# A change to a kernel

A Trainium2 kernel in Tile. Each change is traced through the code before it is run; then its result is given, and at the end why.

## The inputs

From the reference program:

~~~python
D_MODEL = 1024
BATCH = 1
SEQ = 1024
DEPTH = 1
CHUNK = 64
BAND_CHUNKS = 9
ATTN_HEADS = 8
HEAD_DIM = 64
ATTN_WIDTH = ATTN_HEADS * HEAD_DIM
POOL_WINDOWS = (2, 4, 8, 16)
POOL_GROUPS = len(POOL_WINDOWS)
POOL_WIDTH = D_MODEL // 2
POOL_GROUP_DIM = POOL_WIDTH // POOL_GROUPS
MAX_REL_DIST = 256
N_REL = 2 * MAX_REL_DIST + 1
D_FF = 2816
CONV_WIDTH = 3
N_BRANCH = 2
IN_WIDTH = 3 * ATTN_WIDTH + POOL_WIDTH + N_BRANCH * D_MODEL
EPS = 1e-6
kernel_name = "hybrid_chunk_attn_pool_sandwich"
_drawn_inputs = setup_inputs
def setup_inputs(seed: int = 0) -> dict:
    key = jax.random.key(seed)
    ks = jax.random.split(key, 20)
    f32 = jnp.float32
    def nrm(k, shape, s):
        return jax.random.normal(k, shape, f32) * s
    return {
        "x": jax.random.normal(ks[0], (BATCH, SEQ, D_MODEL), f32),
        "norm_mix_pre": 1.0 + nrm(ks[1], (DEPTH, D_MODEL), 0.05),
        "w_in": nrm(ks[2], (DEPTH, D_MODEL, IN_WIDTH), D_MODEL ** -0.5),
        "b_gate": nrm(ks[3], (DEPTH, N_BRANCH * D_MODEL), 0.01),
        "rel_bias": nrm(ks[4], (DEPTH, ATTN_HEADS, N_REL), 0.1),
        "w_attn_out": nrm(ks[5], (DEPTH, ATTN_WIDTH, D_MODEL), ATTN_WIDTH ** -0.5),
        "w_pool_group": nrm(ks[6], (DEPTH, POOL_GROUPS, POOL_GROUP_DIM, POOL_GROUP_DIM), POOL_GROUP_DIM ** -0.5),
        "pool_scale": 1.0 + nrm(ks[7], (DEPTH, POOL_WIDTH), 0.1),
        "w_pool_out": nrm(ks[8], (DEPTH, POOL_WIDTH, D_MODEL), POOL_WIDTH ** -0.5),
        "w_o": nrm(ks[9], (DEPTH, D_MODEL, D_MODEL), D_MODEL ** -0.5),
        "norm_mix_post": 1.0 + nrm(ks[10], (DEPTH, D_MODEL), 0.05),
        "norm_ffn_pre": 1.0 + nrm(ks[11], (DEPTH, D_MODEL), 0.05),
        "w_up": nrm(ks[12], (DEPTH, D_MODEL, 2 * D_FF), D_MODEL ** -0.5),
        "conv_w": nrm(ks[13], (DEPTH, CONV_WIDTH, 2 * D_FF), CONV_WIDTH ** -0.5),
        "conv_b": nrm(ks[14], (DEPTH, 2 * D_FF), 0.01),
        "w_down": nrm(ks[15], (DEPTH, D_FF, D_MODEL), D_FF ** -0.5),
        "norm_ffn_post": 1.0 + nrm(ks[16], (DEPTH, D_MODEL), 0.05),
    }
def setup_inputs(seed=0):
    import zlib
    import numpy as np
    out = dict(_drawn_inputs(seed))
    spreads = {}
    factors = {'b_gate': 8.0, 'rel_bias': 6.42, 'conv_b': 7.049}
    for name, (base, spread) in spreads.items():
        noise = np.random.default_rng([zlib.crc32(name.encode()), seed]).standard_normal(out[name].shape)
        drawn = base * np.exp(spread * noise) if base else spread * noise
        out[name] = __import__('jax').numpy.asarray(drawn.astype(out[name].dtype))
    for name, factor in factors.items():
        out[name] = (out[name] * factor).astype(out[name].dtype)
    return out
~~~

## The kernel

This version passes the check below. Parts that the changes do not touch are left out, as marked.

~~~python
from contextlib import ExitStack, nullcontext
import numpy as np
import concourse.bass as bass
import concourse.tile as tile
from concourse import mybir
from concourse._compat import with_exitstack
from concourse.masks import make_identity
F32 = mybir.dt.float32
F32R = mybir.dt.float32r
AF = mybir.ActivationFunctionType
ALU = mybir.AluOpType
PSUM = bass.MemoryType.PSUM
DRAM = bass.MemoryType.DRAM
P = 128
S = 1024
D = 1024
H = 8
DH = 64
DFF = 2816
NG = DFF // P
POOL_WINDOWS = (2, 4, 8, 16)
EPS = 1e-6
C_BGATE = 0
C_PSCALE = 16
C_CB = 20
C_CW = 64
C_INV = 196
NCOL = 212
IN_PAIRS = (
# ... lines 30 to 36 left out
def trunk(ctx, tc, xn, xt, w_first, w_in, cols, gain_pre, bias, w_ao, w_pg, w_po, w_o, gains, w_up, w_dn, out):
    nc = tc.nc
    A, V, G = nc.scalar, nc.vector, nc.gpsimd
    def pool(st, name, bufs, **kw):
        if kw.get("space") is not DRAM:
            kw["reuse_waits"] = "tile"
        return st.enter_context(tc.tile_pool(name=name, bufs=bufs, **kw))
    const = pool(ctx, "const", 1)
    rawp = pool(ctx, "rawp", 6)
    wsp = pool(ctx, "wsp", 4)
    dram = ctx.enter_context(tc.tile_pool(name="dram", bufs=1, space=DRAM))
    q_d = dram.tile([4, 2, P, S], F32, name="q_d")
    k_d = dram.tile([4, 2, P, S], F32, name="k_d")
    v_d = dram.tile([4, 2, P, 1024], F32, name="v_d")
    u_d = dram.tile([4, P, S], F32, name="u_d")
    sig_d = dram.tile([16, P, S], F32, name="sig_d")
    tb_d = dram.tile([8, P, S], F32, name="tb_d")
    x1_d = dram.tile([8, P, D], F32, name="x1_d")
    g_d = dram.tile([NG, P, S], F32, name="g_d")
    c1_d = dram.tile([16, P, 512], F32, name="c1_d")
    e_d = dram.tile([2, 3, P, 512], F32, name="e_d")
    cv = const.tile([P, NCOL], F32, name="cv")
    ident = const.tile([P, P], F32, name="ident")
    def raw_tile(name):
        return rawp.tile([P, 2048], F32, tag="raw", name=name)
    def split(hi, lo, src, eng=None):
        r = A.copy(hi, src)
        (eng or V).tensor_tensor(lo, src, hi.bitcast(F32), ALU.subtract)
        return r
    def mm3(ps, wh, wl, xh, xl, start, stop):
        n = len(wh)
        for i in range(n):
            for p, (a, b) in enumerate(((wh, xh), (wh, xl), (wl, xh))):
                nc.tensor.matmul(
                    ps, a[i], b[i],
                    start=start and i == 0 and p == 0,
                    stop=stop and i == n - 1 and p == 2,
                    skip_group_check=True,
                )
    casts = []
    def split_w(src, name, eng=None, place=None):
        if place is not None:
            wt = place()
            wh, wl = wt[:, 0], wt[:, 1]
        else:
            wh = wsp.tile([P, 4, P], F32R, tag="wh", name=f"wh_{name}")
            wl = wsp.tile([P, 4, P], F32R, tag="wl", name=f"wl_{name}")
        casts.append(split(wh, wl, src, eng))
        return wh, wl
    def half_product(raw, X, psp, name, t, tag, evict, ns=1, ws=None, place=None, eng=None):
        w = raw.rearrange("p (f q k c) -> p f q k c", f=2, q=2, k=4)
        acc = [psp.tile([P, 512], F32, tag=tag, name=f"{name}_{f}{t}") for f in range(2)]
        ws = {} if ws is None else ws
        for n in range(ns):
            c = slice(n * 512 // ns, (n + 1) * 512 // ns)
            for i in range(2):
                for f in range(2):
# ... lines 94 to 96 left out
                    th, tl = X[i, t]
                    mm3(acc[f][:, c], [wh[:, k] for k in range(4)], [wl[:, k] for k in range(4)],
                        [th[:, k, c] for k in range(4)], [tl[:, k, c] for k in range(4)], i == 0, i == 1)
        for f in range(2):
            evict(f, t, acc[f], None)
    def operands(tp, q, X=None):
        X = X or {}
        T = {f"B{i + 1}{j + 1}": x for (i, j), x in X.items()}
        def sp(name, src, tag=None, cols=False):
            tag = tag or name
            hi = tp.tile([P, 4, 512], F32R, tag=f"{tag}h", name=f"{name}h")
            lo = tp.tile([P, 4, 512], F32R, tag=f"{tag}l", name=f"{name}l")
            for c in range(2):
                s = (slice(None), slice(None), slice(256 * c, 256 * c + 256)) if cols else (
                    slice(None), slice(2 * c, 2 * c + 2))
                split(hi[s], lo[s], src[s], G if name in () else None)
            T[name] = (hi, lo)
            return hi, lo
        def sub(o, a, b, eng):
            for c in range(2):
                s = slice(2 * c, 2 * c + 2)
                eng.tensor_tensor(o[:, s], a[:, s], b[:, s], ALU.subtract)
        b11, b12, b21, b22 = q[0, 0], q[0, 1], q[1, 0], q[1, 1]
        def quadrant(i, j):
            X[i, j] = sp(f"B{i + 1}{j + 1}", q[i, j], "T4" if (i, j) == (0, 1) else None, True)
        def rest():
            sub(b11, b12, b11, V)
            sp("T1", b11)
            sub(b12, b22, b12, V)
            sub(b11, b22, b11, V)
            sp("T2", b11)
            sp("T3", b12)
            sub(b21, b21, b11, V)
            sp("T4", b21)
            return T
        return X, quadrant, rest
    class Pair:
        def __init__(self, raw, T, psp, tmp, name, evict, np_=6, eng=G):
            self.early, self.seed, self.eng, self.split, self.tags = False, False, eng, {}, "mm"
            self.weights(raw)
            self.T, self.psp, self.tmp, self.name, self.evict, self.np_ = T, psp, tmp, name, evict, np_
        def weights(self, raw):
            if raw is None:
                return
            w = raw.rearrange("p (f q k c) -> p f q k c", f=2, q=2, k=4)
            self.w11, self.w12, self.w21, self.w22 = w[:, 0, 0], w[:, 0, 1], w[:, 1, 0], w[:, 1, 1]
        def st(self, n):
            return self.tmp.tile([P, 4, P], F32, tag="S", name=f"{n}_{self.name}", bufs=4)
        def pt(self, n):
            return self.tmp.tile([P, 512], F32, tag="pp", name=f"{n}_{self.name}", bufs=self.np_)
        def bank(self, n):
            return self.psp.tile([P, 512], F32, tag=n, name=f"{n}_{self.name}")
        def prep(self, n, wsrc):
            self.split[n] = split_w(wsrc, f"{n}_{self.name}")
        def prod(self, ps, wsrc, tn, start, n):
            if n not in self.split:
                self.prep(n, wsrc)
            wh, wl = self.split.pop(n)
            th, tl = self.T[tn]
            mm3(ps, [wh[:, i] for i in range(4)], [wl[:, i] for i in range(4)],
                [th[:, i] for i in range(4)], [tl[:, i] for i in range(4)], start, True)
        def first(self):
            self.s1 = self.st("s1")
            self.eng.tensor_tensor(self.s1, self.w21, self.w22, ALU.add)
        def sums(self):
            self.s2, self.s4, self.s3 = self.st("s2"), self.st("s4"), self.st("s3")
            self.eng.tensor_tensor(self.s2, self.s1, self.w11, ALU.subtract)
            self.eng.tensor_tensor(self.s4, self.w12, self.s2, ALU.subtract)
            self.eng.tensor_tensor(self.s3, self.w11, self.w21, ALU.subtract)
        def p5(self):
            self.Y = self.bank("Y")
            self.c5 = self.pt("p5")
            self.prod(self.Y, self.s1, "T1", True, "5")
            if self.early and not self.seed:
                V.tensor_tensor(self.c5, self.Y, self.c1, ALU.add)
            else:
                A.copy(self.c5, self.Y)
        def begin(self, w, c1):
            self.early, self.c1 = True, c1
            if w is None:
                return
            w = w.rearrange("p (q k c) -> p q k c", q=2, k=4)
            self.w11, self.w12 = w[:, 0], w[:, 1]
        def p1(self):
            if self.early:
                self.X = self.bank(self.tags[0])
            else:
                self.X = self.bank("X")
                self.c1 = self.pt("p1")
            self.prod(self.X, self.w11, "B11", True, "1")
            A.copy(self.c1, self.X)
        def p2(self):
            Z = self.bank(self.tags[1] if self.early else "Z")
            self.prod(Z, self.w12, "B21", True, "2")
            self.evict(0, 0, Z, self.c1)
        def p6(self):
            self.u2 = self.pt("u2")
            if self.early:
                self.X = self.bank("X")
            if self.seed:
                A.copy(self.X, self.c1)
            self.prod(self.X, self.s2, "T2", self.early and not self.seed, "6")
            if self.early and not self.seed:
                V.tensor_tensor(self.u2, self.X, self.c1, ALU.add)
            else:
                A.copy(self.u2, self.X)
        def p3(self):
            self.prod(self.Y, self.s4, "B22", False, "3")
            self.evict(0, 1, self.Y, self.u2)
        def p7(self, last):
            self.prod(self.X, self.s3, "T3", False, "7")
            if last:
                self.c7 = self.pt("p7")
                A.copy(self.c7, self.X)
            self.evict(1, 1, self.X, self.c5)
        def p4(self, last):
            X, c = (self.bank("Z"), self.c7) if last else (self.X, self.c1 if self.early and not self.seed else None)
            self.prod(X, self.w22, "T4", last, "4")
            self.evict(1, 0, X, c)
    def run_pair(pair, after, hooks=(), begun=False):
        hooks = dict(hooks)
        def hook(n):
            if n in hooks:
                hooks[n]()
# ... lines 221 to 236 left out
    eps = const.tile([P, 1], F32, name="eps")
    G.memset(eps, EPS)
    def rstd_of(r, ssq, tmp, n, off=eps):
        v = tmp.tile([P, n], F32, tag="rs_v", name="rs_v")
        s = tmp.tile([P, n], F32, tag="rs_s", name="rs_s")
        a = tmp.tile([P, n], F32, tag="rs_a", name="rs_a")
# ... lines 243 to 246 left out
            V.scalar_tensor_tensor(a, r, r, v, ALU.mult, ALU.mult)
        else:
            V.tensor_tensor(a, r, r, ALU.mult)
            V.tensor_tensor(a, a, v, ALU.mult)
        V.tensor_scalar(a, a, -0.5, 1.5, ALU.mult, ALU.add)
        V.tensor_tensor(r, r, a, ALU.mult)
        return root
    def transpose_to(q, src, t, ps_tile, ev="AA"):
        js = slice((t % 4) * P, (t % 4) * P + P)
        for i in range(2):
            ps = ps_tile()
            for b in range(4):
                c = (4 * i + b) * P
                nc.tensor.transpose(ps[:, b * P:(b + 1) * P], src[:, c:c + P], ident)
            (A.copy if ev[i] == "A" else V.tensor_copy)(
                q[i, t // 4][:, :, js], ps.rearrange("p (k n) -> p k n", k=4))
    class Halves:
        def __init__(self, *parts):
            self.parts = parts
        def __getitem__(self, at):
            return self.parts[at[1] // 2][:, at[1] % 2]
    mx = [[], []]
    heads, last = {}, {}
    hdp = ExitStack()
    hd = pool(hdp, "heads", 1)
    def load_head(h):
        m, e = h // 2, h % 2
        qk = hd.tile([P, 2, S], F32R, tag=f"qk{e}", name=f"qk{h}")
        kl = hd.tile([P, S], F32R, tag=f"kl{e}", name=f"kl{h}")
        bt = hd.tile([P, 640], F32, tag=f"bt{e}", name=f"bt{h}")
        qs, kh = qk[:, 0], qk[:, 1]
        nc.sync.dma_start(qs.bitcast(F32), q_d[m].rearrange("i (r e) n -> (i r) e n", e=2)[:, e])
        ks = k_d[m].rearrange("i (r e) n -> (i r) e n", e=2)[:, e]
        nc.sync.dma_start(kh.bitcast(F32), ks)
        nc.sync.dma_start(kl[0:64].bitcast(F32), ks[64:128])
        nc.sync.dma_start(kl[64:128].bitcast(F32), ks[0:64])
        last["load"] = nc.sync.dma_start(bt, bias[h])
        heads[h] = qs, kh, kl, bt
    with ExitStack() as ph:
        Tp = pool(ph, "Tp1", 1)
        tmp = pool(ph, "tmp1", 2)
        psp = pool(ph, "ps1", 2, space=PSUM)
        raws = {}
        def load_win(pi):
            raws[pi] = raw_tile(f"win{pi}")
            nc.sync.dma_start(raws[pi], w_in[pi])
        def half_tile(name):
            return tmp.tile([P, 512], F32, tag="pp", bufs=6, name=name)
        def out_tile(f, dt=F32):
            return tmp.tile([P, 512], dt, tag="hl", name=f)
        def two(tag, name):
            return [Tp.tile([P, 4, 512], F32R, tag=tag + x, name=name + x) for x in "hl"]
        XR = [(hd.tile([P, 4, 512], F32R, tag=f"qk{i}", name=f"XRh{i}"),
               Halves(*[hd.tile([P, 2, 512], F32R, tag=f"{x}{i}", name=f"XRl{i}{x}") for x in ("kl", "bt")]))
              for i in range(2)]
        xts = []
        for n, tag in enumerate(("T1h", "T1l", "T2h", "T2l")):
            x2 = Tp.tile([P, 2, D], F32, tag=tag, name=f"x{n}")
            xts += [x2[:, 0], x2[:, 1]]
        sq = Tp.tile([P, D], F32, tag="B22h", name="sq")
        Tp.tile([P, D], F32, tag="B22l", name="b22l")
        wr = [raw_tile(f"wfirst{i}").rearrange("p (k n) -> p k n", k=4) for i in range(2)]
        q = {(i, j): raw_tile(f"xq{i}{j}").rearrange("p (k n) -> p k n", k=4)
             for j in range(2) for i in range(2)}
        for tag in "mYXZ":
            psp.tile([P, 512], F32, tag=tag, name=f"bank{tag}")
        gn = const.tile([P, 8], F32, name="gn")
        A.dma_start(gn, gain_pre)
        NP = len(IN_PAIRS)
        w12 = {}
        def load_w12(n):
            w12[n] = tmp.tile([P, 1024], F32, tag="o", bufs=4, name=f"w12_{n}")
            nc.sync.dma_start(w12[n], w_in[n][:, :1024])
        for c in (slice(0, 1), slice(1, 2), slice(2, 4)):
            nc.sync.dma_start(q[0, 0][:, c], xt[0, 0][:, c])
            nc.sync.dma_start(wr[0][:, c], w_first[0][:, c])
        for c in (slice(0, 2), slice(2, 4)):
            nc.sync.dma_start(q[1, 0][:, c], xt[1, 0][:, c])
            nc.sync.dma_start(wr[1][:, c], w_first[1][:, c])
        load_w12(4)
        for n in range(4):
            nc.sync.dma_start(xts[n], xn[n])
        nc.sync.dma_start(cv, cols)
        load_w12(5)
        nc.sync.dma_start(q[0, 1], xt[0, 1])
        load_w12(6)
        for n in range(4, 8):
            nc.sync.dma_start(xts[n], xn[n])
        load_w12(7)
        nc.sync.dma_start(q[1, 1], xt[1, 1])
        warm = const.tile([P, 1], F32, name="warm")
        G.memset(warm, 1.0)
        A.activation(warm, warm, AF.Sqrt)
        make_identity(nc, ident)
        def gain(i, k):
            return gn[:, 4 * i + k:4 * i + k + 1]
        def split_raw(i, k):
            hi, lo = XR[i]
            A.activation(hi[:, k], q[i, 0][:, k], AF.Identity, scale=gain(i, k))
            V.scalar_tensor_tensor(lo[:, k], q[i, 0][:, k], gain(i, k), hi[:, k].bitcast(F32),
                                   ALU.mult, ALU.subtract)
        def products(acc, i, k):
            place = None if i else lambda: Tp.tile([P, 2, 4, P], F32R, tag=("T3h", "T3l", "T4h", "T4l")[k], name="w0s")
            wh, wl = split_w(wr[i][:, k].rearrange("p (b c) -> p b c", b=4), f"first{i}{k}", None, place)
            th, tl = XR[i]
            for p, (w, x) in enumerate(((wh, th), (wh, tl), (wl, th))):
                for b in range(4):
                    nc.tensor.matmul(acc[b], w[:, b], x[:, k], start=k == p == 0,
                                     stop=k == 3 and p == 2, skip_group_check=True)
        ssq = tmp.tile([P, 8], F32, tag="ssq", name="ssq", bufs=1)
        rst = tmp.tile([P, 8], F32, tag="rst", name="rst", bufs=1)
        Rb = {}
        def scales(j):
            s = slice(4 * j, 4 * j + 4)
            for t in range(4 * j, 4 * j + 4):
                A.activation(sq, xts[t], AF.Square, accum_out=ssq[:, t:t + 1])
            return rstd_of(rst[:, s], ssq[:, s], tmp, 4)
        def spread(j):
            bc = tmp.tile([P, 4, P], F32, tag="S", name=f"bc{j}", bufs=4)
            V.tensor_copy(bc, rst[:, 4 * j:4 * j + 4].unsqueeze(2).to_broadcast([P, 4, P]))
            ps = psp.tile([P, 512], F32, tag="mX"[j == 0], name=f"rps{j}")
            for t in range(4):
                nc.tensor.transpose(ps[:, t * P:(t + 1) * P], bc[:, t], ident)
            Rb[j] = out_tile(f"R{j}") if j else tmp.tile([P, 512], F32, name="R0", bufs=1)
            A.copy(Rb[j], ps)
        def normalise(i, j):
            for k in range(4):
                x = q[i, j][:, k]
                V.scalar_tensor_tensor(x, x, gain(i, k), Rb[j], ALU.mult, ALU.mult)
        T = {"B11": XR[0], "B21": XR[1]}
        def operand(name, src):
            hi, lo = T[name] = two(name, name)
            for c in range(2):
                s = slice(2 * c, 2 * c + 2)
                split(hi[:, s], lo[:, s], src[:, s])
        def sub(o, a, b):
            for c in range(2):
                s = slice(2 * c, 2 * c + 2)
                V.tensor_tensor(o[:, s], a[:, s], b[:, s], ALU.subtract)
        def store_split(dst, src, eng, scale=None):
            d = tmp.tile([P, 2, 512], F32R, tag="o", bufs=4, name="hl")
            hi, lo = d[:, 0], d[:, 1]
            if scale is None:
                split(hi, lo, src)
            else:
                A.activation(hi, src, AF.Copy, scale=scale)
                V.scalar_tensor_tensor(lo, src, scale, hi.bitcast(F32), ALU.mult, ALU.subtract)
            eng.dma_start(dst.rearrange("a p n -> p a n"), d.bitcast(F32))
        vds = []
        def put(fb, f, t, d, src):
# ... lines 397 to 411 left out
        def evict_in(fb):
            def evict(f, t, ps, add):
                d = half_tile(f"d{fb[f]}_{t}")
                if add is not None:
                    V.tensor_tensor(d, ps, add, ALU.add)
                elif fb[f] < 16:
                    A.copy(d, ps)
                if (f, t, fb) == (1, 1, IN_PAIRS[-4]):
                    A.activation(warm, d[:, :1], AF.Exp, scale=0.0)
                put(fb, f, t, d, ps if add is None else d)
            return evict
        def values():
            for b, t, d in vds:
                pv = psp.tile([P, 512], F32, tag="m", name="vps")
                for i in range(4):
                    nc.tensor.transpose(pv[:, i * P:(i + 1) * P], d[:, i * P:(i + 1) * P], ident)
                pv = pv.rearrange("p (k h d) -> p k h d", k=4, h=2)
                vt = tmp.tile([P, 4, 2, 2, DH], F32R, tag="o", bufs=4, name="vt")
                split(vt[:, :, :, 0, :], vt[:, :, :, 1, :], pv)
                nc.sync.dma_start(v_d[b - 8, t], vt.bitcast(F32).rearrange("p k h a d -> p (k h a d)"))
            vds.clear()
        def pooled_load(m):
            u = tmp.tile([P, S], F32, tag="o", name=f"u{m}", bufs=4)
            nc.sync.dma_start(u, u_d[m])
            return u
        def pooled_path(m, u):
            w = POOL_WINDOWS[m]
            src = u
            step = 1
            while step < w:
                dst = tmp.tile([P, S], F32, tag="o", bufs=4, name=f"pl{m}_{step}")
                V.tensor_copy(dst[:, :step], src[:, :step])
                V.tensor_tensor(dst[:, step:], src[:, step:], src[:, :S - step], ALU.add)
                src = dst
                step *= 2
            e = w - 1
            V.tensor_tensor(src[:, :e], src[:, :e], cv[:, C_INV:C_INV + e], ALU.mult)
            V.tensor_tensor(src[:, :e], src[:, :e], u[:, :e], ALU.subtract)
            V.scalar_tensor_tensor(src[:, e:], src[:, e:], 1.0 / w, u[:, e:], ALU.mult, ALU.subtract)
            hi = tmp.tile([P, S], F32R, tag="o", bufs=4, name=f"pdh{m}")
            lo = tmp.tile([P, S], F32R, tag="o", bufs=4, name=f"pdl{m}")
            split(hi, lo, src)
            return m, hi, lo
        def pooled_out(m, hi, lo):
            wg = tmp.tile([P, P], F32, tag="S", bufs=4, name=f"wg{m}")
            nc.sync.dma_start(wg, w_pg[m])
            wgh = out_tile(f"wgh{m}", F32R)[:, :P]
            wgl = out_tile(f"wgl{m}", F32R)[:, :P]
            split(wgh, wgl, wg)
            for j in range(2):
                s = slice(512 * j, 512 * j + 512)
                ps = psp.tile([P, 512], F32, tag="m", name=f"mxp{m}")
                mm3(ps, [wgh], [wgl], [hi[:, s]], [lo[:, s]], True, True)
                mo = half_tile(f"mo{m}")
                A.activation(mo, ps, AF.Identity, scale=cv[:, C_PSCALE + m:C_PSCALE + m + 1])
                split(*(mx[x][m // 2][:, m % 2, s] for x in range(2)), mo)
        first_yb = []
        def split_yb(m):
            wr = tmp.tile([P, 4, P], F32, tag="S", name=f"wr_yb{m}", bufs=4)
            (G if m else nc.sync).dma_start(wr, w_po[m])
            first_yb.append(split_w(wr, f"yb{m}", V))
        pairs = []
        def begin(n):
            p = Pair(None, T, psp, tmp, f"i{n}", None, 6, V if n < 3 else G)
            p.begin(w12.get(n), half_tile(f"c1_{n}"))
            p.seed = True
            p.tags = ("XY", "YZ", "XZ", "Ym")[n - 4 if n < 6 else 2 + n % 2]
            def evict(f, t, ps, add):
                d = half_tile(f"d{IN_PAIRS[n][0]}_0")
                V.tensor_tensor(d, ps, add, ALU.add)
                V.tensor_tensor(d, d, Rb[0], ALU.mult)
                put(IN_PAIRS[n], 0, 0, d, d)
            p.evict = evict
            pairs.append(p)
            return p
        def keep_p1(n):
            A.dma_start(c1_d[n], pairs[n].c1)
        def turn(n):
            p = pairs[n]
            p.weights(raws[n])
            p.c1 = tmp.tile([P, 512], F32, tag="c1", name=f"c1b_{n}", bufs=1)
            nc.sync.dma_start(p.c1, c1_d[n])
            V.tensor_tensor(p.c1, p.c1, Rb[0], ALU.mult)
            p.evict = evict_in(IN_PAIRS[n])
            return p
        acc = [[psp.tile([P, 512], F32, tag=tag, name=f"first{i}{b}") for b, tag in enumerate(t)]
               for i, t in enumerate(("XXYY", "ZZmm"))]
        with tc.manual_schedule(engines={nc.scalar.engine}):
            for i in range(2):
                for k in range(4):
                    split_raw(i, k)
                    products(acc[i], i, k)
            for n in range(4):
                A.copy(begin(n).c1, acc[0][n])
            begin(4)
            pairs[4].prep("1", pairs[4].w11)
            pairs[4].prep("2", pairs[4].w12)
            for n in range(4):
                keep_p1(n)
            scales(0)
        pairs[4].p1()
        keep_p1(4)
        spread(0)
        pairs[4].p2()
        for n in range(4):
            pairs[n].evict(0, 0, acc[1][n], pairs[n].c1)
        load_win(0)
        load_win(1)
        extra = {
            5: (lambda: normalise(0, 0), lambda: scales(1)),
            6: (lambda: spread(1), lambda: normalise(0, 1)),
            7: (lambda: sub(q[0, 0], q[0, 1], q[0, 0]),),
            8: (lambda: operand("T1", q[0, 0]), lambda: normalise(1, 1)),
            9: (lambda: sub(q[0, 0], q[1, 1], q[0, 0]),),
            10: (lambda: operand("T2", q[0, 0]),),
            11: (lambda: operand("B22", q[1, 1]),),
            12: (lambda: normalise(1, 0), lambda: sub(q[0, 1], q[1, 1], q[0, 1])),
            13: (lambda: operand("T3", q[0, 1]),),
            14: (lambda: sub(q[1, 0], q[1, 0], q[0, 0]),),
        }
        for n in range(5, NP):
            if n + 3 < NP:
                load_w12(n + 3)
            p = begin(n)
            with tc.high_priority():
                p.prep("1", p.w11)
            p.p1()
            keep_p1(n)
            with tc.high_priority():
                p.prep("2", p.w12)
            p.p2()
            values()
            for x in extra.get(n, ()):
                x()
        values()
        pair, nxt, third = turn(0), turn(1), pairs[2]
        pair.first()
        pair.sums()
        with tc.high_priority():
            pair.prep("5", pair.s1)
            pair.prep("6", pair.s2)
        pair.p5()
        nxt.first()
        with tc.high_priority():
            nxt.prep("5", nxt.s1)
        pair.prep("3", pair.s4)
        nxt.p5()
        pair.prep("7", pair.s3)
        pair.p6()
        nxt.sums()
        pair.p3()
        operand("T4", q[1, 0])
        nxt.p6()
        nxt.prep("3", nxt.s4)
        nxt.p3()
        pair.p7(False)
        load_win(2)
        load_win(3)
        turn(2)
        third.first()
        nxt.p7(False)
        third.sums()
        pair.p4(False)
        third.p5()
        nxt.p4(False)
        pair, pd = third, None
        for pi in range(2, NP):
            fb = IN_PAIRS[pi]
            for n in (pi + 1, pi + 2):
                if n < NP and n not in raws and (pi < 9 or n == pi + 1):
                    load_win(n)
            if pi in (7, 11):
                for x in range(2):
                    mx[x].append(rawp.tile([P, 2, S], F32R, tag="raw", name=f"mx{x}{pi}"))
            m = {6: 0, 8: 1, 10: 2, 12: 3}.get(pi)
            u = None if m is None else pooled_load(m)
            after = turn(pi + 1) if pi + 1 < NP else None
            run_pair(pair, after,
                     {"p6": lambda: split_yb(0), "p7": lambda: split_yb(1)} if after is None else (), True)
            pair = after
            values()
            if pd is not None:
                pooled_out(*pd)
            pd = None if u is None else pooled_path(m, u)
        load_head(0)
        load_head(1)
    atp = ExitStack()
    ap_ = pool(atp, "atp", 1, side="right")
    ath = ap_.tile([P, 4, S], F32R, name="ath")
    atl = ap_.tile([P, 4, S], F32R, name="atl")
    wrp = pool(atp, "wrp", 2, side="right")
    def load_block(wsrc, m, name):
        wr = wrp.tile([P, 4, P], F32, tag="wr", name=f"wr_{name}{m}")
        nc.sync.dma_start(wr, wsrc[m])
        return wr
    def out_block(wr, m, xh, xl, ps_tile, name, eng=None):
        wh, wl = split_w(wr, f"{name}{m}", eng)
        r = []
        for j in range(2):
            s = slice(512 * j, 512 * j + 512)
            ps = ps_tile(s)
            mm3(ps, [wh[:, i] for i in range(4)], [wl[:, i] for i in range(4)],
                [xh[:, i, s] for i in range(4)], [xl[:, i, s] for i in range(4)], True, True)
            r.append((s, ps))
        return r
    yas = {}
    def load_ya(m):
        st = wrp.tile([P, 2, S], F32, tag="ya", name=f"ya{m}", bufs=3)
        nc.sync.dma_start(st[:, 0], sig_d[m])
        nc.sync.dma_start(st[:, 1], tb_d[m])
        yas[m] = st[:, 0], st[:, 1], load_block(w_ao, m, "ya")
    with ExitStack() as ph:
# ... lines 624 to 628 left out
        psf.tile([P, 512], F32, tag="f", name="bankf")
        def load_pair(m):
            vv = rawp.tile([P, 8, 2, 2, DH], F32R, tag="raw", name=f"vv{m}")
            nc.sync.dma_start(vv.bitcast(F32).rearrange("p (t k) h a d -> p t (k h a d)", t=2),
                              v_d[m].rearrange("t p n -> p t n"))
            vvs[m] = vv
        def load_wy(m):
            wys[m] = atn.tile([P, 4, P], F32, tag="wy", name=f"wr_yb{m}")
            nc.sync.dma_start(wys[m], w_po[m])
        def load_yb(m):
            if 2 < m < 8:
                load_wy(m)
            sg = atn.tile([P, S], F32, tag="sg", name=f"sgb{m}")
            nc.sync.dma_start(sg, sig_d[8 + m])
            ybs[m] = sg
        def scores(h, J):
            qs, kh, kl, bt = heads[h]
            pes = []
            for a in range(2):
# ... lines 648 to 650 left out
                pst = psS.tile([P, 1024], F32, tag="s", name="pst")
# ... lines 652 to 667 left out
                sm = atn.tile([P, 640], F32, tag="sm", name="sm", bufs=3)
                so = sm.rearrange("p (c n) -> p c n", c=2) if n == 640 else sm[:, :n]
                st = atn.tile([P, 4], F32, tag="st", name="st", bufs=6)
                V.tensor_tensor_reduce(so, sv, bv, -1.0, 3e38, ALU.add, ALU.min, st[:, 0:1])
                pe = atn.tile([P, 640], F32, tag="pe", name="pe", bufs=6)
# ... lines 673 to 678 left out
        def transposed(J, pes):
# ... lines 680 to 689 left out
            for runs in banks:
                tp = psT.tile([P, 512], F32, tag="t", name="tp")
# ... lines 692 to 706 left out
        def values_of(h, J):
            m, e = h // 2, h % 2
            vv = vvs[m]
            if J % 2 == 0:
                avs[h] = psf.tile([P, 512], F32, tag="f", name="f")
# ... lines 712 to 724 left out
            sm2 = atn.tile([P, 512], F32, tag="sm2", name="sm2")
# ... lines 726 to 729 left out
        def yb_units():
            for m in range(8):
                sg = ybs[m]
                wh, wl = first_yb[m] if m < 2 else split_w(wys[m], f"yb{m}", V)
                for j in range(2):
                    s = slice(512 * j, 512 * j + 512)
                    ps = psf.tile([P, 512], F32, tag="f" if m == 0 and j else "yb", name="ybp")
                    for i in (0, 2):
# ... lines 738 to 747 left out
                        yield
        with tc.high_priority():
            load_yb(0)
            pend = {0: scores(0, 0)}
# ... lines 752 to 754 left out
        PT = []
        for i in range(2):
            pth = atn.tile([P, 6, 256], F32R, name=f"pth{i}", bufs=1)
            ptl = atn.tile([P, 6, 256], F32R, name=f"ptl{i}", bufs=1)
# ... lines 759 to 763 left out
        NU = [2, 2, 0, 1, 0, 1, 1, 2] + [0, 1, 1, 2] * 5 + [0, 1, 1, 1, 1, 1]
        steps = [(h, J) for h in range(H) for J in range(4)]
        for i in range(len(steps) + 2):
            if 0 < i < len(steps):
                h, J = steps[i]
                if J == 0 and 0 < h < 7:
                    load_head(h + 1)
                    if h % 2:
                        with tc.issue_after(last["load"].ins):
                            load_pair(h // 2 + 1)
                pend[i] = scores(h, J)
            if i == 1:
                with tc.issue_after(last["pst"].ins):
                    for _ in range(NU[i]):
                        next(units)
            if 1 <= i <= len(steps):
                transposed(steps[i - 1][1], pend.pop(i - 1))
            if i == 0:
                with tc.issue_after(last["pst"].ins):
                    for _ in range(NU[i]):
                        next(units)
# ... lines 785 to 798 left out
    mix = [[[(mp if j else home).tile([P, 4, 512], F32R, tag=f"m{i + 1}{x}", name=f"mix{j}{i}{x}")
# ... lines 800 to 802 left out
    def load_wo(k2):
        raw = raw_tile(f"wo{k2}")
        nc.sync.dma_start(raw.rearrange("p (k n) -> p k n", k=2),
                          w_o[2 * k2:2 * k2 + 2].rearrange("k p n -> p k n"))
        return raw
    def split_wo(raw, wop, eng=None):
        for k in range(2):
            hi = wop.tile([P, D], F32R, tag="woh", name="woh")
            lo = wop.tile([P, D], F32R, tag="wol", name="wol")
            split(hi, lo, raw[:, k * D:(k + 1) * D], eng)
            wo.append((hi, lo))
    with ExitStack() as ph:
        psy = pool(ph, "psy", 2, space=PSUM)
        wraw = []
        for m in range(8):
# ... lines 818 to 822 left out
            y = psy.tile([P, S], F32, tag="y", name="y")
            out_block(wr, m, ath, atl, lambda s: y[:, s], "ya", G if m else V)
            for s in (slice(0, S),) if m < 7 else (slice(0, 512), slice(512, S)):
                V.tensor_tensor(sg[:, s], y[:, s], sg[:, s], ALU.mult)
# ... lines 827 to 838 left out
    def load_wup(g):
        raws[g] = raw_tile(f"wup{g}")
        nc.sync.dma_start(raws[g], w_up[g])
# ... lines 842 to 845 left out
    with ExitStack() as ph:
# ... lines 847 to 849 left out
        gp = tmp.tile([P, D], F32, name="gp", bufs=1)
        gf = tmp.tile([P, D], F32, name="gf", bufs=1)
# ... lines 852 to 854 left out
        def load_x(t):
            xts[t] = tmp.tile([P, D], F32, tag="xt", name=f"xt{t}", bufs=3)
            nc.sync.dma_start(xts[t], xn[t])
        pss = []
        def norms(t, xt, ps):
            st = tmp.tile([P, 4], F32, tag="st4", name=f"st{t}")
            x1 = tmp.tile([P, D], F32, tag="x1", name=f"x1_{t}", bufs=1)
            tg = tmp.tile([P, D], F32, tag="tg", name=f"tg{t}", bufs=1)
            A.activation(x1, ps, AF.Square, accum_out=st[:, 0:1])
            V.tensor_tensor(tg, ps, gp, ALU.mult)
            rstd_of(st[:, 1:2], st[:, 0:1], tmp, 1)
            V.scalar_tensor_tensor(x1, tg, st[:, 1:2], xt, ALU.mult, ALU.add)
            (nc.sync if t < 7 else G).dma_start(x1_d[t], x1)
            A.activation(xt, x1, AF.Square, accum_out=st[:, 2:3])
            V.tensor_tensor(tg, x1, gf, ALU.mult)
            rstd_of(st[:, 3:4], st[:, 2:3], tmp, 1)
            V.tensor_scalar(xt, tg, st[:, 3:4], None, ALU.mult)
        def turn(t):
            transpose_to(q, xts[t], t, lambda: pst4.tile([P, 512], F32, tag="tp4", name="tp4"))
        X = {}
        def first(i):
            hi = home.tile([P, 4, 512], F32R, tag=f"m{i + 1}h", name=f"B{i + 1}1h")
            lo = home.tile([P, 4, 512], F32R, tag=f"m{i + 1}l", name=f"B{i + 1}1l")
            for c in range(4):
                split(hi[:, c], lo[:, c], q[i, 0][:, c])
            X[i, 0] = (hi, lo)
# ... lines 881 to 884 left out
        for t in range(8):
            if 0 < t < 7:
                load_x(t + 1)
            xt = xts[t]
            ps = psw.tile([P, D], F32, tag="wo", name=f"wops{t}")
            mh, ml = mix[t // 4]
# ... lines 891 to 903 left out
            pss.append(ps)
        with tc.high_priority():
            norms(7, xts[7], pss[7])
        turn(6)
        ups = [Pair(raws[g], Tu, psu, None, f"u{g}", None, 4, V) for g in range(2)]
        Tu["B11"], Tu["B21"] = X[0, 0], X[1, 0]
        for n, w, b in (("1", ups[0].w11, "B11"), ("2", ups[0].w12, "B21")):
            acc0.append(ups[0].bank("m"))
            ups[0].prod(acc0[-1], w, b, True, n)
        turn(7)
    mixp.close()
    KH = NG // 2
    CH = (range(0, 4), range(4, 8), range(8, KH))
# ... lines 917 to 931 left out
    def split_a(src, n):
        hi, lo = split_w(src.rearrange("p (k c) -> p k c", k=4), n)
        return hi.rearrange("p k c -> p (k c)"), lo.rearrange("p k c -> p (k c)")
    with ExitStack() as ph:
        tmp = pool(ph, "tmp5", 2)
        Tp = pool(ph, "Tp5", 1)
        psp = pool(ph, "ps5", 2, space=PSUM)
        hus, hcs, added = {}, {}, {}
        def new_hu(g):
            hus[g] = [tmp.tile([P, S], F32, tag="hu", name=f"hu{g}_{f}", bufs=4) for f in range(2)]
        def evict_up(g):
            def evict(f, t, ps, add):
                if g not in hus:
                    new_hu(g)
                d = hus[g][f][:, 512 * t:512 + 512 * t]
                with tc.high_priority() if (f, t) == (1, 1) else nullcontext():
                    if add is None:
                        A.copy(d, ps)
                    else:
                        added[f, t] = V.tensor_tensor(d, ps, add, ALU.add)
            return evict
        def pair_up(g):
            return Pair(raws[g], Tu, psp, tmp, f"u{g}", evict_up(g), 4, V if g == 5 else G)
        def operand(name, src):
            hi, lo = Tu[name] = [Tp.tile([P, 4, 512], F32R, tag=name + x, name=name + x) for x in "hl"]
            for c in range(2):
                s = slice(2 * c, 2 * c + 2)
                split(hi[:, s], lo[:, s], src[:, s])
        def sub(o, a, b):
            for c in range(2):
                s = slice(2 * c, 2 * c + 2)
                V.tensor_tensor(o[:, s], a[:, s], b[:, s], ALU.subtract)
        def ahead(g):
            p = Pair(None, Tu, psu, tmp, f"u{g}", None, 4)
            w = Tp.tile([P, 1024], F32, tag=("T3h", "T3l", "T4h")[g - 2], name=f"w12_{g}")
            nc.sync.dma_start(w, w_up[g][:, :1024])
            p.begin(w, p.pt("p1"))
            def evict(f, t, ps, add):
                d = p.pt("p2")
                V.tensor_tensor(d, ps, add, ALU.add)
                nc.sync.dma_start(e_d[0, g - 2], d)
            def first():
                p.p1()
                nc.sync.dma_start(e_d[1, g - 2], p.c1)
            def prep(n):
                with tc.high_priority():
                    p.prep(n, p.w11 if n == "1" else p.w12)
            p.evict, p.first_product, p.early_prep, p.seed = evict, first, prep, True
            return p
        def turn_of(p, g):
            new_hu(g)
            nc.sync.dma_start(hus[g][0][:, :512], e_d[0, g - 2])
            p.evict = evict_up(g)
        def conv(g, f):
            b = g + NG * f
            hu = hus[g][f]
            c = hcs[g, f] = tmp.tile([P, S], F32, tag="hc", name=f"hc{g}_{f}", bufs=3)
            A.activation(c, hu, AF.Identity, scale=cv[:, C_CW + 88 + b:C_CW + 89 + b],
                         bias=cv[:, C_CB + b:C_CB + b + 1])
            for i in range(2):
                n = 2 - i
                w = C_CW + 44 * i + b
                V.scalar_tensor_tensor(c[:, n:], hu[:, :S - n], cv[:, w:w + 1], c[:, n:],
                                       ALU.mult, ALU.add)
        def gate(g):
            val, gt = hcs[g, 0], hcs[g, 1]
            A.activation(gt, gt, AF.Gelu_apprx_tanh)
            V.tensor_tensor(val, val, gt, ALU.mult)
            (G if g >= NG - 2 else nc.sync).dma_start(g_d[g], val)
        seq = [0, 1, 5, 2, 6, 3, 7, 4] + list(range(8, NG))
        for at, g in enumerate(seq):
# ... lines 1003 to 1010 left out
            if g == 0:
                new_hu(0)
                new_hu(1)
                for i, p in enumerate(ups):
                    p.early, p.tmp, p.c1, p.evict = True, tmp, hus[i][1][:, :512], evict_up(i)
                p0, p1 = ups
                A.copy(p0.c1, acc0[0])
                p0.evict(0, 0, acc0[1], p0.c1)
                es = {g: ahead(g) for g in (2, 3, 4)}
                e2, e3, e4 = es[2], es[3], es[4]
                p1.prep("1", p1.w11)
                p1.prep("2", p1.w12)
                p1.p1()
                e2.early_prep("1")
                ready = casts[-1].ins
                p1.p2()
                e2.early_prep("2")
                sub(q[0, 0], q[0, 1], q[0, 0])
                e2.first_product()
                e3.early_prep("1")
                with tc.issue_after(ready):
                    operand("T1", q[0, 0])
                e2.p2()
                e3.early_prep("2")
                p0.first()
                sub(q[0, 0], q[1, 1], q[0, 0])
                e3.first_product()
                e4.early_prep("1")
# ... lines 1039 to 1053 left out
                p1.prep("5", p1.s1)
                sub(q[0, 1], q[1, 1], q[0, 1])
                p0.p3()
                p0.prep("7", p0.s3)
# ... lines 1058 to 1061 left out
                p1.p6()
                sub(q[1, 0], q[1, 0], q[0, 0])
                p1.prep("3", p1.s4)
                p1.p3()
# ... lines 1066 to 1070 left out
                for i, p in enumerate((e2, e3, e4)):
                    p.c1 = c1s[:, i]
                pair = pair_up(5)
                pair.first()
# ... lines 1075 to 1081 left out
            elif g != 1:
# ... lines 1083 to 1093 left out
                def early(at=at, prev=prev):
                    if at == 2:
                        gate(0)
                        conv(prev, 0)
                    conv(prev, 1)
                def late(at=at, g=g, pair=pair):
                    with tc.issue_after(added[1, 1].ins) if at < 5 else nullcontext():
                        conv(g, 0)
                run_pair(pair, after, {"p1": early, "p6": lambda prev=prev: gate(prev), "p7": late}, begun)
                pair = after
            if g == NG - 1:
                with tc.high_priority():
                    pre = [(split_a(blk["a11"][k], f"p1a{k}"), split_a(blk["b11"][k], f"p1b{k}")) for k in range(2)]
                conv(g, 1)
                gate(g)
    upp.close()
    with ExitStack() as ph:
# ... lines 1111 to 1113 left out
        def place(shape, dt, tag, name=None):
            return dn.tile(shape, dt, tag=tag, name=name or tag)
# ... lines 1116 to 1119 left out
        for n in ("b11_2", "b21_0", "a12_0", "a12_1", "b21_1", "b21_2", "a21_0", "b22_0", "b12_0", "a12_2",
                  "a21_1", "b22_1", "b12_1", "a21_2", "b22_2", "b12_2", "a22_0", "a22_1", "a22_2"):
            load_chunk(n[:3], int(n[-1]), places.get(n))
        a11, a12, a21, a22 = (blk[n] for n in ("a11", "a12", "a21", "a22"))
        b11, b12, b21, b22 = (blk[n] for n in ("b11", "b12", "b21", "b22"))
        p1 = dn.tile([P, 4, 512], F32, name="p1")
        p7 = dn.tile([P, 4, 512], F32, name="p7")
        X = [psd.tile([P, 512], F32, name=f"X{t}") for t in range(4)]
        Y = [psd.tile([P, 512], F32, name=f"Y{t}") for t in range(4)]
        def split_b(src, n):
            hi = ring.tile([P, 512], F32R, tag="bh", name=f"bh_{n}")
            lo = ring.tile([P, 512], F32R, tag="bl", name=f"bl_{n}")
            split(hi, lo, src)
            return hi, lo
        def prod_t(ps, t, oa, ob, start, stop):
            tk = slice(t * P, t * P + P)
            mm3(ps[t], [o[0][:, tk] for o in oa], [o[1][:, tk] for o in oa],
                [o[0] for o in ob], [o[1] for o in ob], start, stop)
        def prod(ps, a, b, n, start, sums=(), ks=range(KH)):
            for k in ks:
                for eng, o, x, y, op in sums:
                    eng.tensor_tensor(o[k], x[k], y[k], op)
                with tc.high_priority() if k < 2 and n != "p1" else nullcontext():
                    oa, ob = split_a(a[k], f"{n}a{k}"), split_b(b[k], f"{n}b{k}")
                for t in range(4):
                    prod_t(ps, t, [oa], [ob], start and k == 0, k == KH - 1)
        SUB, ADD = ALU.subtract, ALU.add
        with tc.high_priority():
            for k in range(2):
                for t in range(4):
# ... lines 1150 to 1193 left out
        def stat(tt, c, src):
            if tt not in st:
                st[tt] = ring.tile([P, 4], F32, tag="st6", name=f"st6_{tt}", bufs=8)
            A.activation(sq, src, AF.Square, accum_out=st[tt][:, c:c + 1])
            if c == 0:
                V.tensor_scalar(st[tt][:, 2:3], st[tt][:, 0:1], 1.0 / D, EPS, ALU.mult, ALU.add)
        def finish(tt, o):
            s = st[tt]
            rstd_of(s[:, 3:4], s[:, 1:2], ring, 1, s[:, 2:3])
            for c in range(2):
                V.scalar_tensor_tensor(o[c], o[c], s[:, 3:4], x1s[tt][:, h[c]], ALU.mult, ALU.add)
                nc.sync.dma_start(out[tt][:, h[c]], o[c])
# ... lines 1206 to 1222 left out
def _layout(inp):
# ... lines 1224 to 1226 left out
    r["xn"] = x.reshape(8, P, D)
    r["xt"] = x.reshape(2, 512, 2, 4, P).transpose(2, 0, 4, 3, 1)
    def pairs(w, pr):
        nb = w.shape[1] // P
        w = w.reshape(2, 4, P, nb, P)
        w = w[:, :, :, np.array(pr)]
        return w.transpose(3, 2, 4, 0, 1, 5).reshape(len(pr), P, 2048)
# ... lines 1234 to 1236 left out
    r["w_first"] = w_in.reshape(2, 4, P, -1, P)[:, :, :, np.array(IN_PAIRS[:4])[:, 0]].transpose(
        0, 2, 1, 3, 4).reshape(2, P, 4, 512)
    r["w_in"] = pairs(w_in, IN_PAIRS)
    inv = np.broadcast_to((1.0 / np.arange(1, 17)).astype(np.float32)[:, None], (16, P))
    cw = a["conv_w"][0].reshape(3 * 44, P)
# ... lines 1242 to 1248 left out
    def blocks(w):
        return w.reshape(4, P, 8, P).transpose(2, 1, 0, 3)
# ... lines 1251 to 1254 left out
    r["gains"] = np.concatenate([a["norm_mix_pre"], a["norm_mix_post"], a["norm_ffn_pre"], a["norm_ffn_post"]], 0)
    r["w_up"] = pairs(a["w_up"][0], [(i, NG + i) for i in range(NG)])
    r["w_dn"] = a["w_down"][0].reshape(NG, P, D)
    return {k: np.ascontiguousarray(v) for k, v in r.items()}
def kernel(**inputs):
# ... lines 1260 to 1263 left out
    for name, a in _layout(inputs).items():
        arrays[f"in_{name}"] = a
        args.append(nc.dram_tensor(f"in_{name}", a.shape, mybir.dt.from_np(a.dtype),
                                   kind="ExternalInput").ap())
    args.append(nc.dram_tensor("out_0_dram", (8, P, D), F32, kind="ExternalOutput").ap())
    with tile.TileContext(nc) as tc:
        trunk(tc, *args)
    r = run_bass_kernel_spmd(nc, [arrays], core_ids=[0])
    return r.results[0]["out_0_dram"].reshape(1, S, D)
~~~

## The check

Each version is built for the chip and then run in the instruction-level simulator with its race detector on. The run must end, and the outputs must be finite and agree with the reference within bounds. A version can fail by a data race, a semaphore race, a deadlock, NaN or inf, wrong values, a read of memory that it has not written, or a refusal by the build. The simulator fills memory that was never written with NaN and refuses most reads of bytes that still belong to an earlier tile. Tile gives a tile its slot at its first write; tiles of one tag take their slots in the order in which the code first writes them, while other ready work may be reordered; a deadlock over slots is found when the kernel is built.

## Change 1, to the kernel above

~~~diff
--- before.py
+++ after.py
@@ -304,7 +304,7 @@
             x2 = Tp.tile([P, 2, D], F32, tag=tag, name=f"x{n}")
             xts += [x2[:, 0], x2[:, 1]]
         sq = Tp.tile([P, D], F32, tag="B22h", name="sq")
-        Tp.tile([P, D], F32, tag="B22l", name="b22l")
+        c1_4 = Tp.tile([P, 4, 512], F32, tag="B22l", name="c1_4")
         wr = [raw_tile(f"wfirst{i}").rearrange("p (k n) -> p k n", k=4) for i in range(2)]
         q = {(i, j): raw_tile(f"xq{i}{j}").rearrange("p (k n) -> p k n", k=4)
              for j in range(2) for i in range(2)}
@@ -328,12 +328,11 @@
             nc.sync.dma_start(xts[n], xn[n])
         nc.sync.dma_start(cv, cols)
         load_w12(5)
-        nc.sync.dma_start(q[0, 1], xt[0, 1])
-        load_w12(6)
         for n in range(4, 8):
             nc.sync.dma_start(xts[n], xn[n])
+        load_w12(6)
         load_w12(7)
-        nc.sync.dma_start(q[1, 1], xt[1, 1])
+        nc.sync.dma_start(q[0, 1], xt[0, 1])
         warm = const.tile([P, 1], F32, name="warm")
         G.memset(warm, 1.0)
         A.activation(warm, warm, AF.Sqrt)
@@ -473,7 +472,7 @@
         pairs = []
         def begin(n):
             p = Pair(None, T, psp, tmp, f"i{n}", None, 6, V if n < 3 else G)
-            p.begin(w12.get(n), half_tile(f"c1_{n}"))
+            p.begin(w12.get(n), half_tile(f"c1_{n}") if n > 3 else c1_4[:, n])
             p.seed = True
             p.tags = ("XY", "YZ", "XZ", "Ym")[n - 4 if n < 6 else 2 + n % 2]
             def evict(f, t, ps, add):
@@ -513,25 +512,29 @@
         keep_p1(4)
         spread(0)
         pairs[4].p2()
-        for n in range(4):
-            pairs[n].evict(0, 0, acc[1][n], pairs[n].c1)
-        load_win(0)
-        load_win(1)
+        def first_results():
+            for n in range(4):
+                pairs[n].evict(0, 0, acc[1][n], pairs[n].c1)
+        def roots():
+            with tc.issue_after(scales(1).ins):
+                first_results()
         extra = {
-            5: (lambda: normalise(0, 0), lambda: scales(1)),
+            5: (roots, lambda: normalise(0, 0)),
             6: (lambda: spread(1), lambda: normalise(0, 1)),
             7: (lambda: sub(q[0, 0], q[0, 1], q[0, 0]),),
             8: (lambda: operand("T1", q[0, 0]), lambda: normalise(1, 1)),
             9: (lambda: sub(q[0, 0], q[1, 1], q[0, 0]),),
             10: (lambda: operand("T2", q[0, 0]),),
             11: (lambda: operand("B22", q[1, 1]),),
-            12: (lambda: normalise(1, 0), lambda: sub(q[0, 1], q[1, 1], q[0, 1])),
+            12: (lambda: load_win(0), lambda: load_win(1), lambda: normalise(1, 0), lambda: sub(q[0, 1], q[1, 1], q[0, 1])),
             13: (lambda: operand("T3", q[0, 1]),),
             14: (lambda: sub(q[1, 0], q[1, 0], q[0, 0]),),
         }
         for n in range(5, NP):
             if n + 3 < NP:
                 load_w12(n + 3)
+            if n == 6:
+                nc.sync.dma_start(q[1, 1], xt[1, 1])
             p = begin(n)
             with tc.high_priority():
                 p.prep("1", p.w11)
@@ -540,7 +543,8 @@
             with tc.high_priority():
                 p.prep("2", p.w12)
             p.p2()
-            values()
+            if n == 9:
+                values()
             for x in extra.get(n, ()):
                 x()
         values()
~~~

### Trace

**Step 1. The hunks.**
1. The unwritten `b22l` becomes `c1_4`, [128,4,512] F32, pool `Tp` (bufs 1), tag "B22l".
2. Sync loads are reordered: `xts[4..7]` come earlier, `q[0,1]` comes last, and the `q[1,1]` load leaves this place (tag "raw", bufs 6).
3. `begin(n)` for n ≤ 3 takes `c1` from `c1_4[:, n]` instead of tag "pp".
4. The four first evictions move into `roots`, behind `scales(1)`, at the end of trip 5. They touch `acc[1]` (PSUM tags Z, Z, m, m) and "pp".
5. `load_win(0)` and `load_win(1)` move to extra 12 (tag "raw").
6. The `q[1,1]` load is issued at the start of trip 6.
7. `values()` in the loop runs only at n == 9 (PSUM "m", SBUF "o", frees "pp" tiles).

`put`, `rstd_of`, `run_pair` and the contents of `IN_PAIRS` are left out.

**Step 2. `c1_4`: size, writers, slot.** The tile holds 4·512·4 = 8192 bytes per partition. `two("B22", …)` already puts an 8192-byte tile on "B22l", so nothing grows. `A.copy(begin(n).c1, acc[0][n])` writes slice n before `keep_p1(n)` and the eviction read it. ScalarE reading PSUM and writing SBUF in fp32 is legal. The last read of `c1_4` is in `roots` (trip 5), and the next tile of the tag is first written by `operand("B22", q[1, 1])` at extra 11. `turn(n)` rebinds `p.c1` to a new tile, so no later read of the old one exists.

**Step 3. PSUM slots with the evictions delayed.** Pool `ps1` has 2 slots per tag. Tags by trip: n=4 "XY", n=5 "YZ", even n ≥ 6 "XZ", odd n ≥ 7 "Ym".
- `acc[0]` on X, X, Y, Y is freed by the four copies.
- Pair 4 takes X (p1) and Y (p2). `spread(0)` indexes `"mX"[True]`, which is X. All are free of `acc[1]`.
- Trip 5: p1 takes Y. p2 runs `Z = self.bank(self.tags[1] ...)`, and "YZ"[1] is "Z".

Both Z slots hold `acc[1][0]` and `acc[1][1]`. Their only readers are the evictions, now written after `p.p2()` of trip 5. So pair 5's p2 matmuls need a slot freed by code that stands later in the text.

**Step 4. Does that close a cycle?** Tile may reorder ready work except for first writes within a tag. The question is whether the evictions depend on pair 5's p2. The eviction is:

`d = half_tile(f"d{IN_PAIRS[n][0]}_0")`, then `V.tensor_tensor(d, ps, add, ALU.add)`.

That add is the only instruction that frees `acc[1][n]`, and it is the first write of a tile with tag "pp". The order of first writes on "pp" in the new text is: c1 of pair 4, d4, c1 of pair 5, d5, d0, d1, d2, d3, c1 of pair 6, and so on.

Tiles of one tag are first written in code order, so d0 comes after d5. The first write of d5 is `V.tensor_tensor(d, ps, add, ALU.add)` in pair 5's p2, which reads the new Z tile. The chain:
- d5's write needs pair 5's p2 matmuls.
- Those need a Z slot.
- A Z slot needs the release of `acc[1][0]` or `acc[1][1]`.
- That release needs the first write of d0 or d1.
- Those come after d5's first write.

**Step 5. Testing the cycle for a way out.**
- A third Z slot? `psp = pool(ph, "ps1", 2, space=PSUM)`, and four tags × 2 slots = 8 banks, which is all of PSUM according to the Trainium skill, "PSUM — Partial Sum Buffer". The `bank{tag}` tiles are never written and take no slot.
- Is `p.tags` changed for n = 5? The line `("XY", "YZ", "XZ", "Ym")[n - 4 if n < 6 else 2 + n % 2]` is context in the diff, and index 1 gives "YZ".
- Is d0 on another tag? Only `c1` moved off "pp". `evict` inside `begin` still calls `half_tile`.
- Does free room in "pp" help? Six slots hold at most four tiles by then, but the obstacle is the order of first writes, not capacity.
- How did the earlier text avoid it? The loop `pairs[n].evict(0, 0, acc[1][n], pairs[n].c1)` stood directly after `pairs[4].p2()`, so d0..d3 preceded d5 and both Z slots were released first. That ordering went with the removed block.

The `issue_after` edge to the root of `scales(1)` adds no loop by itself: `scales(1)` needs `xts[4..7]`, `sq` and the "rs_" tags, none of which waits on Z. The cycle of step 4 holds without it, on every schedule.

**Step 6. Tag "raw".** First writes: `q[0,0]`, `wr[0]`, `q[1,0]`, `wr[1]`, `q[0,1]`, then `q[1,1]` at trip 6, which makes six tiles in six slots. `win0` and `win1` at extra 12 take the slots of `wr[0]` and `wr[1]`, last read by `products`. `q[1,1]` is first read by `normalise(1, 1)` at extra 8, after its load. `q[0,1]` is first read at extra 6. `raws[0]` and `raws[1]` are first used in `turn(0)` and `turn(1)` after the loop. Every read follows its load.

**Step 7. `scales(1)` and `normalise(0, 0)` swapped.** `normalise(0, 0)` needs `Rb[0]`, written in `spread(0)`, and follows the reads of `split_raw(0, k)`. `spread(1)` at extra 6 reads `rst[:, 4:8]`, written in `roots`. Its PSUM tag is `"mX"[False]` = "m", and `acc[1][2]`, `acc[1][3]` are evicted earlier in the text. `roots` calls `.ins` on the return of `rstd_of`, which is `root`. The line defining it is left out.

**Step 8. `values()` only at n == 9.** Entries of `vds` hold their "pp" tile until `values()` runs. Which pairs append is decided in `put` and `IN_PAIRS`, both left out. If six or more "pp" tiles are held before trip 9 or before the call after the loop, a second slot deadlock may arise. With fewer held, `c1_n` and `d` cycle through the remaining slots. The call after the loop still drains anything left, so no V block is lost. This stays open and would lie later than trip 5.

**Step 9. Weighing.** Steps 2, 6 and 7 close. Step 8 is a possible later deadlock of the same kind. Steps 3 to 5 give a cycle from printed lines alone: pair 5's p2 needs a Z slot, the Z slots are freed only by the first writes of d0 and d1, and the "pp" order places those behind d5. A deadlock over slots is found at build time, before any simulation could show a race or wrong values. The forecast is a deadlock reported while the kernel is built.

Verdict before the run: it deadlocks (chance of passing: 8 in 100).

### Result

The version deadlocked.

~~~text
DeadlockException: Deadlock detected!
Tile Z_i5_402 (needed by I-403, InstMatmult from kernel.py::70) is waiting for a slot of tag 'Z' of pool 'ps1' (bufs=2); all of that tag's slots are held by first10_157, first11_158.
Tile rps1_502 (needed by I-503, InstMatmult from kernel.py::368) is waiting for a slot of tag 'm' of pool 'ps1' (bufs=2); all of that tag's slots are held by first12_159, first13_160.
Tile wh_1_i9_614 (needed by I-616, InstTensorCopy from kernel.py::63) is waiting for a slot of tag 'wh' of pool 'wsp' (bufs=4); all of that tag's slots are held by wh_2_i5_398, wh_2_i6_480, wh_2_i7_535, wh_2_i8_579.
Tile s3_i0_981 (needed by I-984, InstTensorTensor from kernel.py::165) is waiting for a slot of tag 'S' of pool 'tmp1' (bufs=4); all of that tag's slots are held by bc1_500, s1_i0_977, s2_i0_979, s4_i0_980.
Tile c1b_1_974 (needed by I-975, InstDMACopy from kernel.py::492) is waiting for a slot of tag 'c1' of pool 'tmp1' (bufs=1); all of that tag's slots are held by c1b_0_971.
Tile win2_1137 (needed by I-1138, InstDMACopy from kernel.py::292) is waiting for a slot of tag 'raw' of pool 'rawp' (bufs=6); all of that tag's slots are held by win0_821, win1_823, xq00_106, xq01_108, xq10_107, xq11_109.
Tile bt0_2993 (needed by I-2998, InstDMACopy from kernel.py::283) is waiting for a slot of tag 'bt0' (without tag= or offset=, a tile's tag is its name) of pool 'heads' (bufs=1); all of that tag's slots are held by XRl0bt_94.
Tile bt1_3001 (needed by I-3006, InstDMACopy from kernel.py::283) is waiting for a slot of tag 'bt1' (without tag= or offset=, a tile's tag is its name) of pool 'heads' (bufs=1); all of that tag's slots are held by XRl1bt_97.
If the tiles on a line above must be live at the same time, raise bufs= for their tag or give some of them another tag.
  line 1273, in kernel: with tile.TileContext(nc) as tc:
~~~

## Trying a fix

Steps 3 and 4 found this: Z_i5_402 waits on tag 'Z' (bufs=2), held by first10_157 and first11_158, freed only by d0 and d1, behind d5 on "pp". Pair 5's p2 needs a bank outside `acc[1]`; X serves and leaves `roots` where the change put it.

~~~diff
--- before.py
+++ after.py
@@ -475,5 +475,5 @@
             p.begin(w12.get(n), half_tile(f"c1_{n}") if n > 3 else c1_4[:, n])
             p.seed = True
-            p.tags = ("XY", "YZ", "XZ", "Ym")[n - 4 if n < 6 else 2 + n % 2]
+            p.tags = ("XY", "YX", "XZ", "Ym")[n - 4 if n < 6 else 2 + n % 2]
             def evict(f, t, ps, add):
                 d = half_tile(f"d{IN_PAIRS[n][0]}_0")
~~~

Pair 5's p2 takes the X slot that the copy into pair 4's `c1` frees, so d5 no longer waits for d0 or d1. `roots` then empties Z and m before trip 6 needs them. X keeps two slots: the tile of `spread(0)` is freed by `A.copy(Rb[j], ps)`. The remaining risk is step 8: V tiles held on "pp" until trip 9, likely at most four of six, which leaves two slots to cycle. Chance of passing: 85 in 100.

The patched version passed the check.

The run confirms that the cycle is gone and that the seven other waits in the message no longer block the build; the patched version was not run on a chip. The patch cures the fault; the only order it adds is that pair 5's second product takes its turn on X. It gives up only pair 5's use of Z for its second product; the delayed evictions, moved loads and `n == 9` stay. Calling `roots` just before trip 5's `p.p2()` is another place, not run. The forecast's "likely at most four of six" rests on left-out lines.

## Why change 1 failed

The deciding rule is Tile's, given under "The check": tiles of one tag are first written in code order, even where other ready work may move. The message names the holders of the slots, not the edge on "pp"; that edge is read from the code.

The build stops; under this order the wait is circular, so no schedule of this text exists.

On a chip. The build stops while the instructions are being ordered, so no program exists and nothing reaches a chip.

The trace in hindsight. Steps 3 to 5 decided it, and they hold.

Step 7 closed `spread(1)` on "m" by text order alone. `rps1_502` does stall there in the failing version, but only because the evictions never run: the patched version leaves its tag alone and passes.

Steps 7 and 8 rested on left-out lines (`rstd_of`, `put`, `IN_PAIRS`) and said so. Step 8's doubt is settled by the run: the patched version keeps `n == 9` and passes, so no second deadlock on "pp" was hidden behind the first. Its bound of six held tiles leaves this out: `evict` writes `d` while it reads `c1`, so both need a slot, and five held tiles would leave the next pair only one until `values()` frees another.

To carry over. When a read that frees tiles is moved later in the text, list every tile requested on those tags in between. If one needs a held slot and the freeing instruction first-writes a tile of a tag that the in-between code also first-writes, with a first write that depends on the requested tile, the code order closes a cycle.
